# A change to a kernel

A Trainium2 kernel in raw Bass. Each change is traced through the code before it is run; then its result is given, and at the end why.

## The inputs

From the reference program:

~~~python
D_MODEL = 2048
BATCH = 1
SEQ = 256
DEPTH = 2
N_MIXERS = 2
N_HEADS = 16
HEAD_DIM = D_MODEL // N_HEADS
D_FF = 4 * D_MODEL
CONV_WIDTH = 3
Q_BLOCK = 128
N_ATTN_LAYERS = (DEPTH + 1) // 2
N_CONV_LAYERS = DEPTH // 2
N_MOD = 6
DEEPNORM_ALPHA = (2.0 * DEPTH) ** 0.25
DEEPNORM_BETA = (8.0 * DEPTH) ** -0.25
LN_EPS = 1e-5
MOD_INIT_SCALE = 0.1
kernel_name = "hybrid_stickbreak_shortconv_deepnorm_adaln"
_drawn_inputs = setup_inputs
def setup_inputs(seed: int = 0) -> dict:
    key = jax.random.key(seed)
    ks = jax.random.split(key, 20)
    d, f = D_MODEL, D_FF
    nrm = jax.random.normal
    x = nrm(ks[0], (BATCH, SEQ, d), jnp.float32)
    c = nrm(ks[1], (BATCH, d), jnp.float32)
    mod_w = nrm(ks[2], (DEPTH, d, N_MOD * d), jnp.float32) * (d ** -0.5) * MOD_INIT_SCALE
    mod_b = nrm(ks[3], (DEPTH, N_MOD * d), jnp.float32) * 0.01
    ln_g = 1.0 + 0.02 * nrm(ks[4], (DEPTH, 2, d), jnp.float32)
    ln_b = 0.02 * nrm(ks[5], (DEPTH, 2, d), jnp.float32)
    v_col_scale = jnp.concatenate([jnp.ones((2 * d,), jnp.float32),
                                   jnp.full((d,), DEEPNORM_BETA, jnp.float32)])
    attn_w_qkv = nrm(ks[6], (N_ATTN_LAYERS, d, 3 * d), jnp.float32) * (d ** -0.5) * v_col_scale
    attn_w_o = nrm(ks[7], (N_ATTN_LAYERS, d, d), jnp.float32) * (d ** -0.5) * DEEPNORM_BETA
    conv_w_in = nrm(ks[8], (N_CONV_LAYERS, d, 3 * d), jnp.float32) * (d ** -0.5)
    conv_w = nrm(ks[9], (N_CONV_LAYERS, CONV_WIDTH, d), jnp.float32) * (CONV_WIDTH ** -0.5)
    conv_b = nrm(ks[10], (N_CONV_LAYERS, d), jnp.float32) * 0.01
    conv_w_out = nrm(ks[11], (N_CONV_LAYERS, d, d), jnp.float32) * (d ** -0.5) * DEEPNORM_BETA
    mlp_w1 = nrm(ks[12], (DEPTH, d, f), jnp.float32) * (d ** -0.5) * DEEPNORM_BETA
    mlp_b1 = nrm(ks[13], (DEPTH, f), jnp.float32) * 0.01
    mlp_w2 = nrm(ks[14], (DEPTH, f, d), jnp.float32) * (f ** -0.5) * DEEPNORM_BETA
    mlp_b2 = nrm(ks[15], (DEPTH, d), jnp.float32) * 0.01
    return {"x": x, "c": c, "mod_w": mod_w, "mod_b": mod_b, "ln_g": ln_g, "ln_b": ln_b,
            "attn_w_qkv": attn_w_qkv, "attn_w_o": attn_w_o,
            "conv_w_in": conv_w_in, "conv_w": conv_w, "conv_b": conv_b, "conv_w_out": conv_w_out,
            "mlp_w1": mlp_w1, "mlp_b1": mlp_b1, "mlp_w2": mlp_w2, "mlp_b2": mlp_b2}
def setup_inputs(seed=0):
    import zlib
    import numpy as np
    out = dict(_drawn_inputs(seed))
    spreads = {}
    factors = {'mod_b': 5.646, 'conv_b': 8.0, 'mlp_b1': 8.0, 'mlp_b2': 5.372}
    for name, (base, spread) in spreads.items():
        noise = np.random.default_rng([zlib.crc32(name.encode()), seed]).standard_normal(out[name].shape)
        drawn = base * np.exp(spread * noise) if base else spread * noise
        out[name] = __import__('jax').numpy.asarray(drawn.astype(out[name].dtype))
    for name, factor in factors.items():
        out[name] = (out[name] * factor).astype(out[name].dtype)
    return out
~~~

## The kernel

This version passes the check below. Parts that the changes do not touch are left out, as marked.

~~~python
from contextlib import ExitStack
import numpy as np
import concourse.bass as bass
from concourse import mybir
F32 = mybir.dt.float32
F32R = mybir.dt.float32r
ALU = mybir.AluOpType
ACT = mybir.ActivationFunctionType
P = 128
CREDIT_RAW = 8
CREDIT_SPLIT = 4
CREDIT_BANKS = 2
CREDIT_STAGE = 2
SHIFT_M, SCALE_M, GATE_M, SHIFT_F, SCALE_F, GATE_F = range(6)
UNITS = 6
def build_trunk(nc, x, c, mod_w, mod_b, ln_g, ln_b, attn_w_qkv, attn_w_o,
                conv_w_in, conv_w, conv_b, conv_w_out, mlp_w1, mlp_b1, mlp_w2, mlp_b2, out):
    _, T, D = x.shape
    DEPTH = mod_w.shape[0]
    FF = mlp_w1.shape[2]
    KT = D // P
    TT = T // P
    HEADS = KT
    GC = 512
    GT = GC // P
    NCH = 8
    CK = KT // NCH
    NG = D // GC
    FC = FF // D
    SLOTS = 4
# ... lines 31 to 35 left out
    LNS = 2 * DEPTH
    assert DEPTH == 2 and T == 2 * P and KT == 16 and conv_w.shape[1] == 3
    W_O = 3 * NG
    W_MLP = [W_O + NG, 0]
    W_CIN = W_MLP[0] + 2 * NG * FC
    W_COUT = W_CIN + 3 * NG
    W_MLP[1] = W_COUT + NG
    W_END = W_MLP[1] + 2 * NG * FC
    W_TAIL = [W_O, W_CIN - NG, W_COUT, W_END - NG]
    N_CHUNKS = W_END * NCH
    S_CONV = NG * FC
    S_MLP = [0, S_CONV + 2 * NG]
    U_MLP = [0, NG * FC + 3 * NG]
    U_CIN = NG * FC
    UNIT_GROUPS = ([W_MLP[0] + f * 2 * NG + g for f in range(FC) for g in range(NG)]
                   + [W_CIN + i for i in range(3 * NG)]
                   + [W_MLP[1] + f * 2 * NG + g for f in range(FC) for g in range(NG)])
    QUADS = P // 32
    SWAP_DMAS = 16 * QUADS
    QUARTERS = KT // GT
# ... lines 56 to 61 stand in the diff
    CHUNKS = [(v, jj) for v, (_, _, jjs) in enumerate(VISITS) for jj in jjs]
    LAST_CHUNK = {v: n for n, (v, _) in enumerate(CHUNKS)}
    N_VISITS = len(VISITS)
    QC = QKV * PART_CH
    BANK0 = N_VISITS - W_O
    def goes_on(v):
        return LEADING <= v < 2 * LEADING or QKV + LEADING <= v < N_VISITS
    MODT = UNITS * KT
    RING = 5
    WIDE = 2 * GC
    WT = WIDE // P
    HALVES = D // WIDE
# ... lines 74 to 78 left out
    PAIRS = KT // 2
    START_TILES = 2 * PAIRS
    PART_OPS = 2 * PAIRS + 1
    def start_tiles(b):
        return slice(b * GT // 2, (b + 1) * GT // 2) if b < 2 else slice((b - 1) * GT, b * GT)
    def unit_of(b):
        return UNIT_ORDER[(b - STARTS) // HALVES], (b - STARTS) % HALVES
    def block_of(unit, half=HALVES - 1):
        return STARTS + HALVES * UNIT_ORDER.index(unit) + half
# ... lines 88 to 129 left out
    TURN_BEHIND = {5: (0,), 6: (1,), 7: (2, 3)}
# ... lines 131 to 141 left out
    def light_step(n):
        while True:
# ... lines 144 to 146 left out
            elif W_CIN <= w < W_COUT:
# ... lines 148 to 156 left out
    for n0, n1, b1 in ((N_MLP0 + 2 * NCH + 4, W_TAIL[1] * NCH + 12, block_of(UNITS + SCALE_F)),
# ... lines 158 to 163 left out
        for n in range(n0, n1):
# ... lines 165 to 167 left out
            if TILES_OF[n] and done % KT == 0:
                b = done // KT
                turn = light_step(n)
                part = light_step(turn + 1)
                TURN_AT[turn], PART_AT[part], FOLD_AT[part + 1 + NCH], MOD_AT[part + 8] = b, b, b, b
                if is_gate(b):
                    LINE_AT[part + 9 + NCH], ROW_AT[part + 11 + NCH] = b, b
# ... lines 175 to 182 left out
    V_LNB = V_LNG + LNS * KT
    V_CW = V_LNB + LNS * KT
# ... lines 185 to 188 left out
    with ctx:
        def sb(name, shape, dt=F32):
            return ctx.enter_context(nc.sbuf_tensor(name, shape, dt))
        def sem(name):
            return ctx.enter_context(nc.semaphore(name))
        with ExitStack() as early:
            q_t = early.enter_context(nc.sbuf_tensor("q_t", [P, KT, T], F32))
            k_t = early.enter_context(nc.sbuf_tensor("k_t", [P, KT, T], F32))
            v_tok = early.enter_context(nc.sbuf_tensor("v_tok", [P, TT, D], F32))
            early.enter_context(nc.sbuf_tensor("under_res", [P, TT, D], F32))
        with ExitStack() as early:
            early.enter_context(nc.sbuf_tensor("under_hid", [P, 2, KT, T], F32R))
            spare_high = early.enter_context(nc.sbuf_tensor("spare_high", [P, SPARES, CK, GC], F32R))
            spare_low = early.enter_context(nc.sbuf_tensor("spare_low", [P, SPARES, CK, GC], F32R))
# ... lines 203 to 205 left out
        res = sb("res", [P, TT, D])
        h_high = sb("h_high", [P, KT, T], F32R)
        h_low = sb("h_low", [P, KT, T], F32R)
        raw = sb("raw", [P, NCH, CK, GC])
        w_high = sb("w_high", [P, SLOTS, CK, GC], F32R)
        w_low = sb("w_low", [P, SLOTS, CK, GC], F32R)
        mod_raw = sb("mod_raw", [P, RING, WIDE])
        mod_acc = sb("mod_acc", [P, 2, WIDE])
        gate_row = sb("gate_row", [P, D])
# ... lines 215 to 232 left out
        coef = sb("coef", [P, LNS - 1, 3, KT])
# ... lines 234 to 238 left out
        stats = sb("stats", [P, TT, NG, 6])
# ... lines 240 to 244 left out
        moments = sb("moments", [P, TT, 2])
# ... lines 246 to 249 left out
        bank = [ctx.enter_context(nc.psum_tensor(f"bank{i}", [P, 512], F32)) for i in range(8)]
        mod_ps = bank[4]
        z_ps = [bank[(5, 6, 7, 0)[s % 4]] for s in range(HEADS - 1)] + [bank[4]]
        o_ps = [bank[2][:, 0:T], bank[3][:, 0:T]]
        x_ps = [bank[5], bank[6], bank[7], bank[4]]
        gate_ps = [bank[4], bank[7]]
        def turned_sums(b):
            return bank[4], bank[1 if b == HEADS_BLOCK else 7]
        c_ps = bank[5][:, 0:KT]
        def start_ps(v):
            return bank[2 * (v % 2)], bank[2 * (v % 2) + 1]
        def x_in_ps(k):
            return bank[5 + k % GT // 2][:, T * (k % 2):T * (k % 2 + 1)]
        def h0_pieces(b):
            if b == 0:
                return [(slice(k, k + 1), stage[:, 0, k:k + 1]) for k in range(GT // 2)]
# ... lines 266 to 271 left out
        c_turned = sem("c_turned")
        small_in = sem("small_in")
        x_in = sem("x_in")
        gate_in = sem("gate_in")
        rows_in = sem("rows_in")
        y_in = sem("y_in")
        consts = sem("consts")
        raw_in = [sem(f"raw_in{j}") for j in range(NCH)]
        mod_in = [sem(f"mod_in{r}") for r in range(RING)]
        raw_used = sem("raw_used")
        high_done = sem("high_done")
        chunk_mult = sem("chunk_mult")
        banks_free = sem("banks_free")
# ... lines 285 to 290 stand in the diff
        pads = sem("pads")
        hidden_high = sem("hidden_high")
        squared = sem("squared")
        mod_chain = sem("mod_chain")
        gate_upper = sem("gate_upper")
        gate_split = sem("gate_split")
        mod_sums = sem("mod_sums")
        mod_reduced = sem("mod_reduced")
        mod_done = sem("mod_done")
        gate_done = sem("gate_done")
        biases_in = sem("biases_in")
        mod_turned = sem("mod_turned")
# ... lines 303 to 307 left out
        gate_rows = sem("gate_rows")
# ... lines 309 to 324 left out
        ln_stat = sem("ln_stat")
        ln_chain = sem("ln_chain")
# ... lines 327 to 354 left out
        END = W_END - NG + NG - 1
        LAST = [w + NG - 1 for w in W_TAIL[:LNS - 1]]
        FIRST = [w + NG for w in W_TAIL[:LNS - 1]]
# ... lines 358 to 364 left out
        def free_after(n):
            w, j = divmod(n, NCH)
            if w == END:
# ... lines 368 to 373 left out
        def chunk_slots(n):
            if n // NCH == END and n % NCH < SLOTS:
                halves = [t[:, :, :].rearrange("p k t -> p (k t)").rearrange("p (s c n) -> p s c n", s=SLOTS, c=CK)
                          for t in (h_high, h_low)]
                return halves[0][:, n % SLOTS], halves[1][:, n % SLOTS]
            slot = slot_of(n)
            if slot >= SLOTS:
                return spare_high[:, slot - SLOTS], spare_low[:, slot - SLOTS]
            return w_high[:, slot], w_low[:, slot]
# ... lines 383 to 386 left out
        scaled = flat(gated[:, :, :])[:, 0:TT * GC].rearrange("p (t n) -> p t n", t=TT)
# ... lines 388 to 392 left out
        def turned_h(q):
            return sig_rows[:, q * GC:(q + 1) * GC].rearrange("p (m t) -> p m t", m=GT)
        def cols(g):
            return slice(g * GC, (g + 1) * GC)
        def toks(t):
            return slice(t * P, (t + 1) * P)
        block = ctx.enter_context(nc.Block())
        @block.sync
        def _(sp_):
            mod_units = mod_rows[0].rearrange("p k (u n) -> p k u n", n=D)
            def weights(w):
                if w < W_MLP[0]:
                    return wo_rows, 0, (w - W_O) * GC
                if W_CIN <= w < W_COUT:
                    n, g = divmod(w - W_CIN, NG)
                    return cin_rows, 0, (1, 2, 0)[n] * D + g * GC
                if W_COUT <= w < W_MLP[1]:
                    return cout_rows, 0, (w - W_COUT) * GC
                layer = int(w >= W_MLP[1])
                f, g = divmod(w - W_MLP[layer], 2 * NG)
                if g < NG:
                    return w1_rows[layer], 0, f * D + g * GC
                return w2_rows[layer], f * KT, (g - NG) * GC
            def load_chunk(n):
                if n < N_O:
                    v, jj = CHUNKS[n]
                    r, g, _ = VISITS[v]
                    k = r * GT + CK * jj
                    src = qkv_rows[:, k:k + CK, g * GC:(g + 1) * GC]
                else:
                    rows, k0, col = weights(n // NCH)
                    k = k0 + CK * (n % NCH)
                    src = rows[:, k:k + CK, col:col + GC]
                sp_.wait_ge(raw_used, n + 1)
                sp_.dma_start(raw[:, n % NCH, :, :], src).then_inc(raw_in[n % NCH], 16)
            def load_tiles(i0, i1):
                for i in range(i0, i1):
# ... lines 430 to 432 left out
                    if b == 0:
                        part, pair = divmod(i, PAIRS)
# ... lines 435 to 438 left out
                    elif b < QUARTERS:
                        sp_.dma_start(mod_raw[:, i % RING, :].rearrange("p (a n) -> p a n", a=2),
                                      mod_units[:, k, 0:2, b * GC:(b + 1) * GC]).then_inc(mod_in[i % RING], 16)
                    else:
                        unit, half = unit_of(b + 1)
# ... lines 444 to 448 left out
            sp_.dma_start(res[:, :, 0:GC], x_rows[:, :, 0:GC]).then_inc(x_in, 16)
# ... lines 450 to 454 left out
            for n in range(FIRST_STEP, N_HEADS + AHEAD):
                load_chunk(n)
                if n == X_LOAD:
                    sp_.dma_start(res[:, :, GC:D], x_rows[:, :, GC:D]).then_inc(x_in, 16)
# ... lines 459 to 486 left out
            def load_row(b):
                i = gates_turned(b) - 1
                sp_.wait_ge(line_out, 16 * (i + 1))
                sp_.wait_ge(banks_free, BANK0 + CREDIT_BANKS + W_TAIL[i // HALVES] + NG)
# ... lines 491 to 510 left out
            for t in range(TT):
                for q in range(NG) if t < TT - 1 else (2, 1, 0, 3):
# ... lines 513 to 518 left out
                    sp_.dma_start(o_rows[:, t, cols(q)], res[:, t, cols(q)]).then_inc(out_dma, 16)
            sp_.wait_ge(out_dma, 16 * NG * TT)
        @block.gpsimd
        def _(pool):
# ... lines 523 to 540 left out
            def coefficients(n):
                half = n % 2
# ... lines 543 to 559 left out
            for q in BY_POOL:
                rows = res[:, TT - 1, cols(q)]
                pool.wait_ge(rows_in, 32 * LNS)
                pool.wait_ge(out_scaled, 1)
                pool.tensor_tensor(rows, rows, b_last[:, cols(q)], ALU.add).then_inc(out_pool, 1)
        COEF_DONE = [4 * (n + 1) for n in range(LNS - 1)]
        @block.scalar
        def _(act):
# ... lines 568 to 576 left out
            for b, parts in enumerate(batches):
                row = 0 if b else KT
                for part in parts:
                    n = part.shape[0]
                    act.dma_start(vrow[row:row + n, b, :], part).then_inc(small_in, 16)
# ... lines 582 to 586 left out
            act.activation(vec[:, 0:V_CW], bank[7][:, 0:V_CW], ACT.Copy).then_inc(turned_out, 1)
            act.activation(vec[:, V_CW:V_ALL], bank[6][:, 0:V_ALL - V_CW], ACT.Copy).then_inc(turned_out, 1)
            def load_gate_biases():
                for i, unit in enumerate(GATES):
                    col = unit % UNITS * D
                    src = mod_b[unit // UNITS, col:col + D]
# ... lines 593 to 595 left out
                    else:
                        act.dma_start(gate_row[:, :], src.partition_broadcast(P)).then_inc(gate_in, 16)
# ... lines 598 to 605 left out
            def high(n):
# ... lines 607 to 613 left out
                act.wait_ge(chunk_mult, free_after(n) + 1 + CREDIT_SPLIT)
                act.activation(chunk_slots(n)[0], raw[:, n % NCH], ACT.Copy).then_inc(high_done, 1)
            def highs(w, late=None, first=SLOTS, late_at=SLOTS + 2):
# ... lines 617 to 622 left out
                act.wait_ge(chunk_mult, w * NCH + (CREDIT_SPLIT + NCH))
# ... lines 624 to 633 left out
            def visit_banks(v):
                r, g, _ = VISITS[v]
                if g >= QK:
                    rows = v_tok[:, :, cols(g - QK)]
                    return [(start_ps(v)[t][:, :], rows[:, t, :]) for t in range(TT)]
                rows = flat((q_t, k_t)[g // NG][:, g % NG * GT:(g % NG + 1) * GT, :])
                return [(start_ps(v)[b][:, :], rows[:, b * 2 * T:(b + 1) * 2 * T]) for b in range(2)]
            def take_out(v):
                act.wait_ge(chunk_mult, LAST_CHUNK[v] + 1 + CREDIT_SPLIT)
# ... lines 643 to 652 left out
            def make_h0(b):
                act.wait_ge(cond_dve, b + 4)
                act.wait_ge(turned, 5 + max(b, 1))
                for ks, rows in h0_pieces(b):
# ... lines 657 to 660 left out
                    act.activation(h_high[:, ks, :], rows, ACT.Copy).then_inc(h0_high, 1)
# ... lines 662 to 715 left out
            def root(n, t):
                i = n * TT + t
                var, r = roots[:, t, 0:1], roots[:, t, 1:2]
                act.wait_ge(ln_chain, 5 * i + 2)
# ... lines 720 to 797 left out
            act.wait_ge(ln_chain, 5 * (n * TT + t) + 5)
# ... lines 799 to 803 left out
            for q in BY_PE:
                act.wait_ge(out_mult, q + 1)
                act.activation(res[:, t, cols(q)], bank[4 + q][:, :], ACT.Copy).then_inc(out_copied, 1)
        @block.vector
        def _(dve):
            dve.nop().then_inc(raw_used, CREDIT_RAW)
            dve.nop().then_inc(post_done, CREDIT_STAGE)
            dve.wait_ge(cond_act, 1)
            dve.tensor_scalar(cond[:, 0, :], cond[:, 0, :], 1.0, None, ALU.add).then_inc(cond_dve, 1)
# ... lines 813 to 815 left out
            dve.tensor_tensor(cond[:, 1, :], cond[:, 0, :], c_ps, ALU.mult).then_inc(cond_dve, 1)
            dve.wait_ge(cond_dve, 3)
            def add_tiles(i0, i1):
                for i in range(i0, i1):
                    b, k = divmod(i, KT)
                    rows = mod_raw[:, i % RING, :]
                    dve.wait_ge(mod_in[i % RING], tile_loaded(i))
                    if b == 0:
                        part, pair = divmod(i, PAIRS)
                        sums = [mod_acc[:, part, 0:GC], mod_acc[:, part, GC:WIDE]]
                        for a in range(2):
                            k = 2 * pair + a
                            if pair == 0:
                                dve.tensor_scalar(sums[a], rows[:, a * GC:(a + 1) * GC], cond[:, 1, k:k + 1], None,
                                                  ALU.mult).then_inc(mod_chain, 1)
                            else:
                                dve.wait_ge(mod_chain, chained(i - 1) - 1 + a)
                                dve.scalar_tensor_tensor(out=sums[a], in0=rows[:, a * GC:(a + 1) * GC],
                                                         scalar=cond[:, 1, k:k + 1], in1=sums[a],
                                                         op0=ALU.mult, op1=ALU.add).then_inc(mod_chain, 1)
                        if pair == PAIRS - 1:
                            dve.wait_ge(mod_chain, chained(i))
                            dve.tensor_tensor(sums[0], sums[0], sums[1], ALU.add).then_inc(mod_chain, 1)
                        continue
                    acc = mod_acc[:, (b + 1) % 2, :]
                    if k == 0:
                        dve.tensor_scalar(acc, rows, cond[:, 1, k:k + 1], None, ALU.mult).then_inc(mod_chain, 1)
                    else:
                        dve.wait_ge(mod_chain, chained(i - 1))
                        dve.scalar_tensor_tensor(out=acc, in0=rows, scalar=cond[:, 1, k:k + 1], in1=acc,
                                                 op0=ALU.mult, op1=ALU.add).then_inc(mod_chain, 1)
            def write_block(b):
                dve.wait_ge(mod_sums, b + 1)
                if not is_gate(b) and b > 1:
                    for i, ps in enumerate(turned_sums(b)):
                        dve.tensor_reduce(sums[:, i * GT:(i + 1) * GT], ps[:, :].rearrange("p (m n) -> p m n", m=GT),
                                          mybir.AxisListType.X, ALU.add).then_inc(mod_reduced, 1)
                    dve.wait_ge(mod_reduced, 2 * reduced(b))
                if b < STARTS:
# ... lines 855 to 857 left out
                    for part, unit in ((0, SHIFT_M), (1, SCALE_M)):
                        t = unit * KT + ks.start
                        dve.tensor_tensor(mod[:, t:t + n], (sums if b > 1 else mod_ps)[:, n * part:n * (part + 1)],
                                          vec[:, V_MODB + t:V_MODB + t + n], ALU.add).then_inc(mod_done, 1)
# ... lines 862 to 865 left out
                unit, half = unit_of(b)
                if is_gate(b):
                    dve.wait_ge(gate_in, 16 * (GATES.index(unit) + 1))
                    for i in range(2):
                        row = gate_row[:, half * WIDE + i * GC:half * WIDE + (i + 1) * GC]
                        dve.tensor_tensor(row, row, gate_ps[i][:, :], ALU.add).then_inc(gate_done, 1)
                    return
                t = unit * KT + half * WT
                dve.tensor_tensor(mod[:, t:t + WT], sums[:, 0:WT], vec[:, V_MODB + t:V_MODB + t + WT],
                                  ALU.add).then_inc(mod_done, 1)
# ... lines 876 to 884 left out
            def sum_parts(b):
                dve.wait_ge(mod_turned, b - TURNED + 1)
                dve.tensor_reduce(part_sums[:, :], turned_parts[:, :].rearrange("p (n j) -> p n j", j=32),
                                  mybir.AxisListType.X, ALU.add).then_inc(parts_summed, 1)
            def finish_sums(b):
                i = b - TURNED
                unit, half = unit_of(b)
                dve.wait_ge(fold_in, 16 * QUADS * (i + 1))
                dve.tensor_reduce(sums[:, 0:WT], folded[:, :, :].rearrange("p a m -> p m a"),
                                  mybir.AxisListType.X, ALU.add).then_inc(fold_used, 1)
                dve.wait_ge(fold_used, i + 1)
                if is_gate(b):
# ... lines 897 to 899 left out
                    dve.tensor_tensor(gate_cols[:, :], sums[:, 0:WT], gate_bias[:, GATES.index(unit) - 1, half],
                                      ALU.add).then_inc(gate_formed, 1)
                    return
                t = unit * KT + half * WT
                dve.tensor_tensor(mod[:, t:t + WT], sums[:, 0:WT], vec[:, V_MODB + t:V_MODB + t + WT],
                                  ALU.add).then_inc(mod_done, 1)
            def gate_ready(n):
                if n:
                    dve.wait_ge(gate_rows, 16 * HALVES * n)
                else:
                    dve.wait_ge(gate_done, 2 * HALVES)
            def low_h0(b):
                pieces = h0_pieces(b)
                for i, (ks, rows) in enumerate(pieces):
                    dve.wait_ge(h0_high, H0_PIECES[b] - len(pieces) + i + 1)
                    dve.tensor_tensor(h_low[:, ks, :], rows, h_high[:, ks, :].bitcast(F32), ALU.subtract
                                      ).then_inc(h0_done, 1)
            def low(n):
                dve.wait_ge(high_done, n + 1)
                high, low_ = chunk_slots(n)
                dve.tensor_tensor(low_, raw[:, n % NCH], high.bitcast(F32), ALU.subtract).then_inc(raw_used, 1)
            def step(n):
                low(n)
# ... lines 923 to 949 left out
            low(0)
            low_h0(0)
            for n in range(1, LEADING):
                add_tiles(start_tile(n), start_tile(n + 1))
                low(n)
# ... lines 955 to 959 left out
            def softplus(s):
# ... lines 961 to 963 left out
                dve.scalar_tensor_tensor(out=sp[s % 3], in0=z_ps[s][:, 0:ZC], scalar=0.0,
                                         in1=soft[s % 2], op0=ALU.max, op1=ALU.add).then_inc(att_sp, 1)
# ... lines 966 to 970 left out
            for s in range(LEAD, STEPS + 1):
# ... lines 972 to 980 left out
                add_tiles(head_tile, head_tile + HEAD_TILES.get(s, 0))
                head_tile += HEAD_TILES.get(s, 0)
            def take(n, g, t):
                w = W_TAIL[n] + g
                if g == NG - 1 and t == 0:
                    dve.wait_ge(half_mult, n + 1)
                else:
                    dve.wait_ge(chunk_mult, w * NCH + CREDIT_SPLIT + NCH)
                gate_ready(n)
                ins = dve.scalar_tensor_tensor(out=scaled[:, t, :], in0=gate_row[:, cols(g)], scalar=1.0,
                                               in1=bank[2 * (g % 2) + t][:, :], op0=ALU.add, op1=ALU.mult)
                if t == 0:
                    ins.then_inc(ln_tmp, 1)
                    dve.wait_ge(ln_tmp, n * NG + g + 1)
                else:
                    ins.then_inc(banks_free, 1)
                    dve.wait_ge(banks_free, BANK0 + CREDIT_BANKS + w + 1)
                rows = res[:, t, cols(g)]
                if n % 2 == 0:
                    ins = dve.scalar_tensor_tensor(out=rows, in0=rows, scalar=ALPHA, in1=scaled[:, t, :],
                                                   op0=ALU.mult, op1=ALU.add)
                else:
                    ins = dve.tensor_tensor(rows, rows, scaled[:, t, :], ALU.add)
# ... lines 1004 to 1016 stand in the diff
                dve.wait_ge(ln_chain, first + 2)
            def newton(n, t):
                first = 5 * (n * TT + t)
                var, r, a = (roots[:, t, i:i + 1] for i in range(3))
                dve.wait_ge(root_act, 2 * (n * TT + t + 1))
                dve.scalar_tensor_tensor(out=a, in0=r, scalar=r, in1=var, op0=ALU.mult, op1=ALU.mult
                                         ).then_inc(ln_chain, 1)
                dve.wait_ge(ln_chain, first + 3)
                dve.tensor_scalar(a, a, -0.5, 1.5, ALU.mult, ALU.add).then_inc(ln_chain, 1)
                dve.wait_ge(ln_chain, first + 4)
                dve.tensor_tensor(r, r, a, ALU.mult).then_inc(ln_chain, 1)
                dve.wait_ge(ln_chain, first + 5)
            def normalise(n, t, q):
                dve.tensor_scalar(res[:, t, cols(q)], res[:, t, cols(q)], moments[:, t, 0:1], roots[:, t, 1:2],
                                  ALU.subtract, ALU.mult).then_inc(xn_done, 1)
            def low_h(n, t, q):
                dve.wait_ge(h_high_done, h_highs(n, t, q))
                hs = slice(q * GT, (q + 1) * GT)
                dve.tensor_tensor(h_low[:, hs, toks(t)], turned_h(q), h_high[:, hs, toks(t)].bitcast(F32),
                                  ALU.subtract).then_inc(h_done, 1)
            def residual(n, i):
                rows = res[:, i // HALVES % TT, i % HALVES * WIDE:(i % HALVES + 1) * WIDE]
                part = slice(i % HALVES * WIDE, (i % HALVES + 1) * WIDE)
                dve.wait_ge(rows_in, 32 * (n + 1))
                dve.wait_ge(xn_turned, (n + 1) * TT * NG)
                if i < TT * HALVES:
                    ins = dve.tensor_tensor(rows, rows, g_row[:, part], ALU.mult)
                else:
                    dve.wait_ge(res_done, 2 * TT * HALVES * n + i - TT * HALVES + 1)
                    ins = dve.tensor_tensor(rows, rows, b_row[:, part], ALU.add)
                ins.then_inc(res_done, 1)
            def tail(n, before=None):
                w0 = W_TAIL[n]
# ... lines 1050 to 1052 left out
                for j in range(SLOTS, NCH):
                    step(last + j)
                    if j == (HELD - 1 if n < LNS - 1 else NCH - 1):
                        take_both(n, NG - 2)
                take(n, NG - 1, 0)
                if n == LNS - 1:
# ... lines 1059 to 1068 left out
                take(n, NG - 1, 1)
# ... lines 1070 to 1086 left out
            def turn_quads(u):
# ... lines 1088 to 1090 left out
                dve.wait_ge(chunk_mult, w * NCH + CREDIT_SPLIT + NCH)
                for t in range(TT):
                    ins = dve.transpose(turned_quads.rearrange("p c (m t s) -> p t m c s", m=GT, t=TT)[:, t],
                                        bank[2 * (u % 2) + t][:, :].rearrange("p (m s c) -> p m c s", m=GT, c=QUADS))
                ins.then_inc(banks_free, 1)
            def turned_hidden(layer, f, g):
                dve.wait_ge(hidden_high, f * NG + g + layer * NG * FC + 1)
                high = hid_high[:, g * GT:(g + 1) * GT, :].bitcast(F32)
                dve.tensor_tensor(by_quads(hid_low[:, g * GT:(g + 1) * GT, :]), feat, by_quads(high), ALU.subtract
                                  ).then_inc(post_done, 1)
            def gather(layer, g):
                n = 2 * layer + 1
                gate_ready(n)
                for t in range(TT):
                    rows = res[:, t, cols(g)]
                    dve.scalar_tensor_tensor(out=scaled[:, t, :], in0=gate_row[:, cols(g)], scalar=1.0,
                                             in1=y_tok[:, t, cols(g)], op0=ALU.add, op1=ALU.mult
                                             ).then_inc(pre_tmp, 1)
                    dve.wait_ge(pre_tmp, (layer * NG + g) * TT + t + 1)
                    dve.scalar_tensor_tensor(out=rows, in0=rows, scalar=ALPHA, in1=scaled[:, t, :],
                                             op0=ALU.mult, op1=ALU.add)
# ... lines 1112 to 1120 left out
            def down_group(layer, f, g):
# ... lines 1122 to 1124 left out
                dve.wait_ge(chunk_mult, w * NCH + CREDIT_SPLIT + NCH)
                for t in range(TT):
                    yt = y_tok[:, t, cols(g)]
                    ins = dve.tensor_tensor(yt, yt, bank[2 * (g % 2) + t][:, :], ALU.add)
# ... lines 1129 to 1138 left out
            def turned_conv(i):
# ... lines 1140 to 1145 left out
                if i >= 2 * NG:
                    hg = hid_high[:, g * GT:(g + 1) * GT, :]
                    dve.tensor_tensor(feat, feat, by_quads(y[:, g * GT:(g + 1) * GT, :]), ALU.mult).then_inc(conv_c, 1)
# ... lines 1149 to 1157 left out
                for m in range(GT):
                    ins = dve.tensor_tensor(gated[:, m, 2:T + 2].rearrange("p (t a s) -> p t a s", t=TT, a=QUADS),
                                            feat[:, m * TT:(m + 1) * TT],
                                            y[:, g * GT + m, :].rearrange("p (t a s) -> p t a s", t=TT, a=QUADS),
                                            ALU.mult)
                ins.then_inc(conv_step, 1)
                steps_ = 1 + 2 * GT
                for tap in (2, 1, 0):
                    for m in range(GT):
# ... lines 1167 to 1169 left out
                        src = gated[:, m, tap:tap + T]
                        dve.wait_ge(conv_step, g * steps_ + (1 if tap == 2 else 1 + (1 - tap) * GT + m + 1))
                        if tap == 2:
                            dve.tensor_scalar(yt, src, vec[:, at:at + 1], vec[:, cb:cb + 1], ALU.mult,
                                              ALU.add).then_inc(conv_step, 1)
                        else:
                            ins = dve.scalar_tensor_tensor(out=yt, in0=src, scalar=vec[:, at:at + 1], in1=yt,
                                                           op0=ALU.mult, op1=ALU.add)
                            if tap == 1:
                                ins.then_inc(conv_step, 1)
                ins.then_inc(post_done, 1)
            for i in range(3 * NG):
                steps(W_CIN + i, None, (lambda: turned_conv(i - 1)) if i else None, SLOTS + 2,
                      (lambda k: residual(1, k)) if i == 1 else None, SLOTS if i else NCH)
                turn_quads(U_CIN + i)
            tail(2, lambda: turned_conv(3 * NG - 1))
            mlp(1)
            n = LNS - 1
# ... lines 1188 to 1194 stand in the diff
                    rows = res[:, t, cols(q)]
                    dve.scalar_tensor_tensor(out=rows, in0=rows, scalar=mean, in1=g_last[:, cols(q)],
                                             op0=ALU.subtract, op1=ALU.mult).then_inc(out_mean, 1)
                    if q == 0:
                        newton(n, t)
                    if t == TT - 1 and q in BY_PE + BY_POOL:
                        continue
                    dve.wait_ge(out_mean, t * NG + q + 1)
                    dve.scalar_tensor_tensor(out=rows, in0=rows, scalar=r, in1=b_last[:, cols(q)],
                                             op0=ALU.mult, op1=ALU.add).then_inc(out_done, 1)
        @block.tensor
        def _(pe):
            pe.nop().then_inc(chunk_mult, CREDIT_SPLIT)
# ... lines 1208 to 1211 left out
            rows = [KT + MODT, MODT, 2 * LNS * KT, 4 * KT, DEPTH * FF // P]
            at = [0, KT + MODT, V_LNG, 0, V_B1 - V_CW]
            for b, n in enumerate(rows):
                dst = bank[7 if b < 3 else 6]
                pe.transpose(dst[:, at[b]:at[b] + n], vrow[0:n, b, :], ident[0:n, 0:n]).then_inc(turned, 1)
            def turn_x(q):
# ... lines 1218 to 1223 left out
                for k in range(GT * q, GT * (q + 1)):
                    for t in range(TT):
                        ins = pe.transpose(x_in_ps(k)[:, toks(t)], res[:, t, k * P:(k + 1) * P], ident[:])
                ins.then_inc(turned, 1)
            turn_x(0)
            def feature_row(dsts, k, wh, wl, first, last):
                for m in range(GT):
                    c = slice(m * P, (m + 1) * P)
                    dst = dsts[m // 2][:, T * (m % 2):T * (m % 2 + 1)]
                    pe.matmul(dst, wh[:, c], h_high[:, k, :], start=first and m % 2 == 0, stop=False,
                              skip_group_check=True)
                    pe.matmul(dst, wh[:, c], h_low[:, k, :], start=False, stop=False, skip_group_check=True)
                    ins = pe.matmul(dst, wl[:, c], h_high[:, k, :], start=False, stop=last,
                                    skip_group_check=True)
                return ins
            def token_row(par, t, k, wh, wl, high, low, first, last):
                dst, c = bank[2 * par + t][:, :], slice(t * P, (t + 1) * P)
                pe.matmul(dst, high[:, k, c], wh, start=first, stop=False, skip_group_check=True)
                pe.matmul(dst, high[:, k, c], wl, start=False, stop=False, skip_group_check=True)
                return pe.matmul(dst, low[:, k, c], wh, start=False, stop=last, skip_group_check=True)
            def token_high(par, t, k, wh, wl, high):
                dst, c = bank[2 * par + t][:, :], slice(t * P, (t + 1) * P)
                pe.matmul(dst, high[:, k, c], wh, start=False, stop=False, skip_group_check=True)
                pe.matmul(dst, high[:, k, c], wl, start=False, stop=False, skip_group_check=True)
            def token_low(par, t, k, wh, low):
                return pe.matmul(bank[2 * par + t][:, :], low[:, k, t * P:(t + 1) * P], wh, start=False,
                                 stop=k == KT - 1, skip_group_check=True)
            def sum_mod(b):
# ... lines 1252 to 1256 left out
                if is_gate(b):
                    for i in range(2):
                        pe.matmul(gate_ps[i][:, :], ones[:], gate_high[:, cols(i)], start=True, stop=False)
                        ins = pe.matmul(gate_ps[i][:, :], ones[:], gate_low[:, cols(i)], start=False, stop=True)
                elif b > 1:
                    for t in range(WT):
                        dst = turned_sums(b)[t // GT][:, t % GT * P:(t % GT + 1) * P]
                        ins = pe.transpose(dst, acc[:, t * P:(t + 1) * P], ident[:])
# ... lines 1265 to 1273 left out
            def scores(s):
# ... lines 1275 to 1277 left out
                elif s >= 4:
                    pe.wait_ge(att_a, s - 3)
                pe.matmul(z[:, 0:T], k_t[:, s, 0:P], q_t[:, s, :], start=True, stop=False,
                          skip_group_check=True)
                pe.matmul(z[:, T:ZC], k_t[:, s, P:T], q_t[:, s, P:T], start=False, stop=False,
                          skip_group_check=True)
                pe.matmul(z[:, 0:ZC].rearrange("p (b q) -> p b q", b=3)[:, 0:3:2, :], masked[:],
                          neg_tri[:].unsqueeze(1).broadcast_to([P, 2, P]), start=False, stop=True,
                          skip_group_check=True).then_inc(att_z, 1)
            def sums(a):
                z, m = z_ps[a], sp[a % 3]
                pe.wait_ge(att_sp, a + 1)
                pe.matmul(z[:, 0:T], neg_tri[:].bitcast(F32), m[:, 0:T], start=False, stop=False, skip_group_check=True)
                pe.matmul(z[:, P:T], neg_ones[:], m[:, T:ZC], start=False, stop=False, skip_group_check=True)
                pe.matmul(z[:, T:ZC], neg_tri[:].bitcast(F32), m[:, T:ZC], start=False, stop=True,
                          skip_group_check=True).then_inc(att_cum, 1)
            def output(o):
                dst = o_ps[o % 2]
# ... lines 1296 to 1300 left out
                pe.matmul(dst, v_tok[:, 0, o * P:(o + 1) * P], probs[:, o % 3, 0:T],
                          start=True, stop=False, skip_group_check=True)
                pe.matmul(dst[:, P:T], v_tok[:, 1, o * P:(o + 1) * P], probs[:, o % 3, T:ZC],
                          start=False, stop=True, skip_group_check=True).then_inc(att_o, 1)
            sum_mod(0)
            for n, (v, jj) in enumerate(CHUNKS):
# ... lines 1307 to 1309 left out
                pe.wait_ge(raw_used, CREDIT_RAW + n + 1)
                wh, wl = w_high[:, n % SLOTS], w_low[:, n % SLOTS]
                for kk in range(CK):
                    k = CK * jj + kk
                    pe.wait_ge(h0_done, k + 1 if r == 0 and jj == 0 else H0_PIECES[r + 1])
                    begins, ends = r == 0 and k == 0, k == GT - 1
                    if g < QK:
                        ins = feature_row(start_ps(v), r * GT + k, wh[:, kk, :], wl[:, kk, :], begins, ends)
                    else:
                        for t in range(TT):
                            ins = token_row(v % 2, t, r * GT + k, wh[:, kk, :], wl[:, kk, :], h_high, h_low,
                                            begins, ends)
                ins.then_inc(chunk_mult, 1)
# ... lines 1323 to 1326 left out
                    turn_x(n // QC + 1)
                if n in SCORES_AT:
                    if SCORES_AT[n] == LEAD - 1:
                        sums(0)
                        pe.wait_ge(mod_reduced, 2 * reduced(HEADS_BLOCK - 1))
                    scores(SCORES_AT[n])
            pe.wait_ge(banks_free, BANK0 + CREDIT_BANKS + W_O - 1)
            def chunk(w, par, j, tiles, high, low):
                pe.wait_ge(raw_used, w * NCH + CREDIT_RAW + j + 1)
                wh, wl = chunk_slots(w * NCH + j)
                for kk in range(CK):
                    for t in tiles:
# ... lines 1339 to 1344 stand in the diff
                for j in range(whole):
                    if ready:
                        ready(j)
                    chunk(w, par, j, range(TT), high, low).then_inc(chunk_mult, 1)
                    sum_after(w * NCH + j)
                for j in range(whole, NCH):
                    ready_high(j)
                    pe.wait_ge(raw_used, w * NCH + CREDIT_RAW + j + 1)
                    wh, wl = chunk_slots(w * NCH + j)
                    for kk in range(CK):
                        for t in range(TT):
                            token_high(par, t, CK * j + kk, wh[:, kk, :], wl[:, kk, :], high)
                for j in range(whole, NCH):
                    ready(j)
                    wh, wl = chunk_slots(w * NCH + j)
                    for kk in range(CK):
                        for t in range(TT):
                            ins = token_low(par, t, CK * j + kk, wh[:, kk, :], low)
                    ins.then_inc(chunk_mult, 1)
                    sum_after(w * NCH + j)
            def last_group(n, par, high, low, ready=None):
                w = W_TAIL[n] + NG - 1
                pe.wait_ge(banks_free, w + BANK0 + 1)
                alone = 0 if w == END else NCH - HELD
                for j in range(alone):
                    if ready:
                        ready(j)
                    chunk(w, par, j, range(TT), high, low).then_inc(chunk_mult, 1)
                    sum_after(w * NCH + j)
                for j in range(alone, NCH):
                    if ready:
# ... lines 1376 to 1385 stand in the diff
                    pe.wait_ge(xn_done, i + 1)
                    if i >= NG:
                        pe.wait_ge(x_free, i - NG + 1)
                    for m in range(GT):
                        at = (q * GT + m) * P
                        ins = pe.transpose(x_ps[i % NG][:, m * P:(m + 1) * P], res[:, t, at:at + P], ident[:])
                    ins.then_inc(xn_turned, 1)
            def first_group(n):
                w = W_TAIL[n] + NG
                pe.wait_ge(banks_free, w + BANK0 + 1)
                for t in range(TT):
                    for j in range(SLOTS):
                        pe.wait_ge(h_done, h_lows(n, t, j * CK // GT))
                        ins = chunk(w, 0, j, (t,), h_high, h_low)
                        if t:
                            ins.then_inc(chunk_mult, 1)
                        elif j == SLOTS - 2:
                            turn_xn(n, 1, range(NG))
                for j in range(SLOTS, NCH):
                    pe.wait_ge(h_done, h_lows(n, 1, j * CK // GT))
                    chunk(w, 0, j, range(TT), h_high, h_low).then_inc(chunk_mult, 1)
# ... lines 1407 to 1417 left out
            def o_ready(j):
                pe.wait_ge(att_lo, CK * (j + 1))
# ... lines 1420 to 1423 left out
            def tail(n, high, low, ready, first_ready, ready_high=None):
                w0 = W_TAIL[n]
                for g in range(NG - 1):
                    group(w0 + g, g % 2, high, low, ready if g else first_ready, None if g else ready_high)
                last_group(n, (NG - 1) % 2, high, low, ready)
                if n < LNS - 1:
                    first_group(n)
            def mlp(layer):
                w0, s0 = W_MLP[layer], S_MLP[layer]
                for f in range(FC):
# ... lines 1434 to 1437 left out
                    def ready(j):
                        pe.wait_ge(post_done, sf + CREDIT_STAGE + CK * j // GT + 1)
                    def ready_high(j):
                        pe.wait_ge(hidden_high, (layer * FC + f) * NG + CK * j // GT + 1)
# ... lines 1442 to 1449 left out
            def conv_ready(j):
                pe.wait_ge(post_done, CREDIT_STAGE + S_CONV + NG + CK * j // GT + 1)
            def conv_ready_high(j):
                pe.wait_ge(conv_c, 2 * (CK * j // GT + 1))
            tail(2, hid_high, hid_low, conv_ready, conv_ready, conv_ready_high)
            mlp(1)
            pe.wait_ge(rows_in, 32 * LNS)
            for q in BY_PE:
                pe.matmul(bank[4 + q][:, :], ident[:], b_last[:, cols(q)], start=True, stop=False)
            pe.wait_ge(diag_done, 1)
            for q in BY_PE:
                pe.wait_ge(out_mean, (TT - 1) * NG + q + 1)
                pe.matmul(bank[4 + q][:, :], root_diag, res[:, TT - 1, cols(q)], start=False, stop=True
# ... lines 1463 to 1479 left out
~~~

## The check

Each version is built for the chip and then run in the instruction-level simulator with its race detector on. The run must end, and the outputs must be finite and agree with the reference within bounds. A version can fail by a data race, a semaphore race, a deadlock, NaN or inf, wrong values, a read of memory that it has not written, or a refusal by the build. The simulator fills memory that was never written with NaN and refuses most reads of bytes that still belong to an earlier tile.

## Change 1, to the kernel above

~~~diff
--- before.py
+++ after.py
@@ -56,6 +56,7 @@
     PART_CH = GT // CK
     QK, QKV = 2 * NG, 3 * NG
     LEADING = 6
+    SPLIT_CH = 3
     VISITS = ([(0, g, (0,)) for g in range(LEADING)] + [(0, g, (1,)) for g in range(LEADING)]
               + [(0, g, (0, 1)) for g in range(LEADING, QKV)]
               + [(r, g, (0, 1)) for r in range(1, QUARTERS) for g in range(QKV)])
@@ -285,6 +286,10 @@
         parts_out = sem("parts_out")
         post_done = sem("post_done")
         half_mult = sem("half_mult")
+        last_half = sem("last_half")
+        last_tmp = sem("last_tmp")
+        last_res = sem("last_res")
+        last_stat = sem("last_stat")
         swapped = sem("swapped")
         y_copied = sem("y_copied")
         lifted = sem("lifted")
@@ -1004,13 +1009,38 @@
                 ins.then_inc(ln_res, 1)
                 dve.wait_ge(ln_res, (n * NG + g) * TT + t + 1)
                 dve.bn_stats(stats[:, t, g, :], rows).then_inc(ln_stat, 1)
+            def take_halves():
+                n, g, t = LNS - 1, NG - 1, TT - 1
+                left, right = slice(0, GC // 2), slice(GC // 2, GC)
+                whole = bank[2 * (g % 2) + t]
+                for i, (c, src) in enumerate(((left, whole[:, left]), (right, whole[:, right]),
+                                              (right, bank[5][:, left]))):
+                    if i < 2:
+                        dve.wait_ge(last_half, 1)
+                        gate_ready(n)
+                    else:
+                        dve.wait_ge(chunk_mult, (W_TAIL[n] + g) * NCH + CREDIT_SPLIT + NCH)
+                    dve.scalar_tensor_tensor(out=scaled[:, t, c], in0=gate_row[:, cols(g)][:, c], scalar=1.0,
+                                             in1=src, op0=ALU.add, op1=ALU.mult).then_inc(last_tmp, 1)
+                    dve.wait_ge(last_tmp, i + 1)
+                    rows = res[:, t, cols(g)][:, c]
+                    dve.tensor_tensor(rows, rows, scaled[:, t, c], ALU.add).then_inc(last_res, 1)
+                    dve.wait_ge(last_res, i + 1)
+                    if i == 0:
+                        dve.bn_stats(stats[:, t, g, :], rows).then_inc(last_stat, 1)
+                    elif i == 2:
+                        dve.bn_stats(stats[:, t - 1, NG - 1, :], rows).then_inc(ln_stat, 1)
             def take_both(n, g):
                 for t in range(TT):
                     take(n, g, t)
             def variance(n, t):
                 first = 5 * (n * TT + t)
                 dve.wait_ge(ln_stat, (n + 1) * NG * TT - (TT - 1 - t))
-                dve.bn_aggr(moments[:, t, :], stats[:, t].rearrange("p g s -> p (g s)")).then_inc(ln_chain, 1)
+                pieces = stats[:, :, :, :].rearrange("p t g s -> p (t g s)")[:, t * NG * 6:(t + 1) * NG * 6]
+                if n == LNS - 1 and t == TT - 1:
+                    pieces = stats[:, :, :, :].rearrange("p t g s -> p (t g s)")[:, (t * NG - 1) * 6:(t + 1) * NG * 6]
+                    dve.wait_ge(last_stat, 1)
+                dve.bn_aggr(moments[:, t, :], pieces).then_inc(ln_chain, 1)
                 dve.wait_ge(ln_chain, first + 1)
                 dve.tensor_scalar(roots[:, t, 0:1], moments[:, t, 1:2], EPS, 1.0, ALU.add, ALU.mult
                                   ).then_inc(ln_chain, 1)
@@ -1188,7 +1218,7 @@
             dve.wait_ge(rows_in, 32 * LNS)
             for t in range(TT):
                 if t:
-                    take(n, NG - 1, t)
+                    take_halves()
                 variance(n, t)
                 mean, r = moments[:, t, 0:1], roots[:, t, 1:2]
                 for q in range(NG):
@@ -1339,6 +1369,20 @@
                         k = CK * j + kk
                         ins = token_row(par, t, k, wh[:, kk, :], wl[:, kk, :], high, low, k == 0, k == KT - 1)
                 return ins
+            def chunk_half(w, par, j, half, high, low):
+                pe.wait_ge(raw_used, w * NCH + CREDIT_RAW + j + 1)
+                wh, wl = chunk_slots(w * NCH + j)
+                t, c = TT - 1, slice(half * GC // 2, (half + 1) * GC // 2)
+                dst = bank[5][:, 0:GC // 2] if half else bank[2 * par + t][:, c]
+                toks_ = slice(t * P, (t + 1) * P)
+                for kk in range(CK):
+                    k = CK * j + kk
+                    pe.matmul(dst, high[:, k, toks_], wh[:, kk, c], start=half == 1 and k == KT - CK * SPLIT_CH,
+                              stop=False, skip_group_check=True)
+                    pe.matmul(dst, high[:, k, toks_], wl[:, kk, c], start=False, stop=False, skip_group_check=True)
+                    ins = pe.matmul(dst, low[:, k, toks_], wh[:, kk, c], start=False, stop=k == KT - 1,
+                                    skip_group_check=True)
+                return ins
             def group(w, par, high, low, ready=None, ready_high=None):
                 pe.wait_ge(banks_free, w + BANK0 + 1)
                 whole = NCH - PART_CH if ready_high else NCH
@@ -1376,10 +1420,20 @@
                         ready(j)
                     ins = chunk(w, par, j, (0,), high, low)
                 ins.then_inc(half_mult, 1)
+                if w == END:
+                    for j in range(NCH - SPLIT_CH):
+                        chunk(w, par, j, (1,), high, low).then_inc(chunk_mult, 1)
+                    for half in range(2):
+                        for j in range(NCH - SPLIT_CH, NCH):
+                            ins = chunk_half(w, par, j, half, high, low)
+                            if half:
+                                ins.then_inc(chunk_mult, 1)
+                        if not half:
+                            ins.then_inc(last_half, 1)
+                    return
                 for j in range(alone, NCH):
                     chunk(w, par, j, (1,), high, low).then_inc(chunk_mult, 1)
-                    if n < LNS - 1:
-                        turn_xn(n, 0, TURN_BEHIND.get(j, ()))
+                    turn_xn(n, 0, TURN_BEHIND.get(j, ()))
             def turn_xn(n, t, parts):
                 for q in parts:
                     i = (n * TT + t) * NG + q
~~~

### Trace

1. Hunks in order.
- Constants: `SPLIT_CH = 3` is added.
- Semaphores: `last_half`, `last_tmp`, `last_res` and `last_stat` are added.
- DVE: `take_halves()` is added. It touches banks 3 and 5, `scaled[:, 1]`, `res[:, 1]`, `stats[:, 1, 3]` and `stats[:, 0, 3]`. `variance` now flattens `stats`, and the final case takes five records.
- DVE end: `take(n, NG - 1, t)` becomes `take_halves()` for t = 1.
- PE: `chunk_half` is added, writing bank 3 left or bank 5 left.
- PE `last_group`: a branch for `w == END` is added, and the `if n < LNS - 1` guard is dropped after it.

2. Constants. D = 2048, GC = 512, NG = 4, KT = 16, NCH = 8, CK = 2, LNS = 4. For END, `par` is `(NG - 1) % 2` = 1, so t = 0 goes to bank 2 and t = 1 to bank 3. DVE's `whole = bank[2 * (g % 2) + t]` with g = 3, t = 1 is also bank 3. The names agree.

3. PE loop by hand. `alone` is 0, so j = 0..7 runs for t = 0 and `half_mult` rises. Then j = 0..4 runs t = 1 over all 512 columns, k = 0..9, with `start` at k = 0. Half 0 runs j = 5, 6, 7 (k = 10..15) into bank 3 columns 0:256, always `start=False`. Half 1 runs the same k into bank 5 columns 0:256, with `start=half == 1 and k == KT - CK * SPLIT_CH`, that is k = 10, which is j = 5, kk = 0.
Are all products present once? Left: k 0..15 in bank 3. Right: k 0..9 in bank 3 and k 10..15 in bank 5. Yes.

4. Accumulation bits. The Trainium skill's PSUM page says `first_mm` clears the bits of the whole bank in the written quadrants, and a later matmul adds where the bit is set. In bank 3 the k = 0 matmul covers all 512 columns, so half 0 adds. In bank 5 the start matmul covers all 128 partitions and 256 columns, and the following ones add. The start on bank 5 cannot clear bank 3. The right half of bank 3 never sees `stop=True`; that page says `last_mm` acts as a plain flag, and every matmul has `skip_group_check=True`. Closed.

5. Operand legality. The moving operand `wh[:, kk, c]` is 256 columns of float32r, with the output 1 KiB inside one bank. Lengths match the stationary `high[:, k, toks_]` of 128 columns. DVE reads one PSUM tensor per instruction, with `gate_row` in SBUF.

6. `chunk_mult` count. Formerly t = 1 gave 8 increments. Now it is 5 from `chunk` and 3 from `if half: ins.then_inc(chunk_mult, 1)`. The wait `(W_TAIL[n] + g) * NCH + CREDIT_SPLIT + NCH` needs the eighth, which is the last bank 5 matmul. Closed. `last_half` rises once, on the last half-0 matmul; TensorE matmuls complete in program order by the skill, so it covers all bank 3 writes.

7. Does DVE read a bank while PE writes it? For i = 0 and 1 DVE reads bank 3 after `last_half`, while PE writes bank 5. For i = 2 it reads bank 5 after its last product. Earlier, `take(n, NG - 1, 0)` reads bank 2 while PE writes bank 3. Up to here nothing collides.

8. What does PE write next? After `mlp(1)` comes `pe.wait_ge(rows_in, 32 * LNS)`, then `pe.matmul(bank[4 + q][:, :], ident[:], b_last[:, cols(q)], start=True, stop=False)` for q in `BY_PE`. No wait on DVE's bank 5 read stands between. If q = 1 were in `BY_PE`, this would overwrite bank 5 while `take_halves` reads it. The definition of `BY_PE` is left out. The evidence: ACT waits `out_mult` at `q + 1`, which fits a set that begins at 0. The final stores go `(2, 1, 0, 3)`; DVE runs q upward, so with q = 2 and 3 on DVE, 1 on GpSimd and 0 on PE the order reads as readiness order. That fits `BY_PE` = (0,), bank 4 only, but (0, 1) is not excluded. This stays open as a risk.

9. Earlier users of bank 5. `x_ps[0]` is bank 5, last written by `turn_xn` in `last_group(2)` and `first_group(2)`. Its contents become `h_high` and `h_low` before the layer-1 MLP matmuls, which `first_group` gates on `h_done`; `low_h` itself waits `h_high_done`. END is far behind those. Printed `turned_sums` and `gate_ps` name banks 4, 7 and 1. No printed later bank 5 user appears besides step 8.

10. `take_halves` arithmetic. n = 3 is odd, and `take` in that case adds without ALPHA; the new lines do `tensor_tensor(rows, rows, scaled, ALU.add)`. The right half receives `(gate + 1) * bank3` and then `(gate + 1) * bank5`, which sums to the whole product by linearity. The `gate_row` slice is `cols(3)` and then the half, matching `res`.

11. Same-engine hazards. Each product increments `last_tmp` and the add waits `i + 1`: 1, 2, 3. Each add increments `last_res` and the next work waits `i + 1`. At i = 2 rewriting `scaled` right follows `last_res` 2, so the read at i = 1 is finished. `bn_stats` at i = 0 reads left after `last_res` 1, and at i = 2 reads right after 3. Closed by `dve.wait_ge(last_res, i + 1)`.

12. Statistics. `bn_stats` at i = 0 writes `stats[:, 1, 3]` over 256 values; at i = 2 `stats[:, t - 1, NG - 1, :]` is `stats[:, 0, 3]`. Was that still needed for t = 0? `variance(3, 0)` ran earlier and ends with waits on `ln_chain` `first + 1` and `first + 2`, so its aggregate had completed. The new slice is `(4 - 1) * 6 : 8 * 6` = 18:48, which is records [0,3], [1,0], [1,1], [1,2], [1,3]: 256 + 512 * 3 + 256 = 2048 values. Would unequal lengths spoil the aggregate? The Trainium skill does not say how the aggregate weights records; six values per record leave room for counts beside means and variances, and a count-weighted merge gives the right result. An unweighted merge would give the two halves too much weight. The first reading is far likelier.

13. Waits before `bn_aggr`. `ln_stat` must reach 4 * 4 * 2 = 32 for t = 1: 31 earlier plus the i = 2 increment. `last_stat` covers the left record. Records g = 0..2 of t = 1 were counted among the 31. For n < 3 the flat slice 0:24 or 24:48 equals the old one.

14. Removed increments. The final `take` no longer raises `banks_free` or `ln_res`. Among the printed waits on `banks_free`, `load_row` uses `W_TAIL[i // HALVES] + NG`, needed for replacing gates after tails 0 to 2; the final tail has no successor. `ln_res` is waited only inside `take` in the printed lines. No wait is stranded there.

15. Dropped guard. The END branch ends in `return`, and END belongs to n = LNS - 1 alone, so `turn_xn` in the second loop still runs only for n < 3.

16. Weighing. Counts, flags and hazards close. The riskiest new access is DVE's read of `bank[5][:, left]`; `chunk_mult` orders it after its producer, and the following PE preload is harmless provided `BY_PE` is bank 4 only, which the store order favours. The forecast is a pass, with a bank 5 race as the main alternative.

Verdict before the run: it passes the check (chance of passing: 73 in 100).

### Result

The version passed the check. It also gave the right result on a Trainium2 chip.

## Why change 1 passed

A near version failed with a data race:

~~~text
PsumBankConflict: PSUM bank conflict (core 0): DVE READ(bank3) and the earlier PE WRITE(bank3) both use PSUM bank 3, partitions 0-31, and nothing orders them: the earlier instruction is PE instruction #10330 and engine DVE is only synchronized with PE instructions through #10318.
Prior Instruction I-22282 :  PE Matmult out=[dt.float32@bank3_set+256:[[512, 128], [1, 256]]] in=[dt.float32r@w_high_set+3840:[[4096, 128], [1, 256]], dt.float32r@hid_low_set+3968:[[4096, 128], [1, 128]]] start_tensor_calc=False stop_tensor_calc=True tile_size=(128, 128) tile_position=(0, 0)  update:S[chunk_mult]++1
[cut]
~~~

From that version to this one (the hunks that bear on the fault; 4 others are left out):

~~~diff
--- before.py
+++ after.py
@@ -1009,24 +1010,25 @@
                 dve.wait_ge(ln_res, (n * NG + g) * TT + t + 1)
                 dve.bn_stats(stats[:, t, g, :], rows).then_inc(ln_stat, 1)
-            def take_half(half):
+            def take_halves():
                 n, g, t = LNS - 1, NG - 1, TT - 1
-                c = slice(g * GC + half * GC // 2, g * GC + (half + 1) * GC // 2)
-                part = slice(half * GC // 2, (half + 1) * GC // 2)
-                if half:
-                    dve.wait_ge(chunk_mult, (W_TAIL[n] + g) * NCH + CREDIT_SPLIT + NCH)
-                else:
-                    dve.wait_ge(last_half, 1)
-                    gate_ready(n)
-                dve.scalar_tensor_tensor(out=scaled[:, t, part], in0=gate_row[:, c], scalar=1.0,
-                                         in1=bank[2 * (g % 2) + t][:, part], op0=ALU.add, op1=ALU.mult
-                                         ).then_inc(last_tmp, 1)
-                dve.wait_ge(last_tmp, half + 1)
-                rows = res[:, t, c]
-                dve.tensor_tensor(rows, rows, scaled[:, t, part], ALU.add).then_inc(last_res, 1)
-                dve.wait_ge(last_res, half + 1)
-                if half:
-                    dve.bn_stats(stats[:, t - 1, NG - 1, :], rows).then_inc(ln_stat, 1)
-                else:
-                    dve.bn_stats(stats[:, t, g, :], rows).then_inc(last_tmp, 1)
+                left, right = slice(0, GC // 2), slice(GC // 2, GC)
+                whole = bank[2 * (g % 2) + t]
+                for i, (c, src) in enumerate(((left, whole[:, left]), (right, whole[:, right]),
+                                              (right, bank[5][:, left]))):
+                    if i < 2:
+                        dve.wait_ge(last_half, 1)
+                        gate_ready(n)
+                    else:
+                        dve.wait_ge(chunk_mult, (W_TAIL[n] + g) * NCH + CREDIT_SPLIT + NCH)
+                    dve.scalar_tensor_tensor(out=scaled[:, t, c], in0=gate_row[:, cols(g)][:, c], scalar=1.0,
+                                             in1=src, op0=ALU.add, op1=ALU.mult).then_inc(last_tmp, 1)
+                    dve.wait_ge(last_tmp, i + 1)
+                    rows = res[:, t, cols(g)][:, c]
+                    dve.tensor_tensor(rows, rows, scaled[:, t, c], ALU.add).then_inc(last_res, 1)
+                    dve.wait_ge(last_res, i + 1)
+                    if i == 0:
+                        dve.bn_stats(stats[:, t, g, :], rows).then_inc(last_stat, 1)
+                    elif i == 2:
+                        dve.bn_stats(stats[:, t - 1, NG - 1, :], rows).then_inc(ln_stat, 1)
             def take_both(n, g):
                 for t in range(TT):
@@ -1373,8 +1374,10 @@
                 wh, wl = chunk_slots(w * NCH + j)
                 t, c = TT - 1, slice(half * GC // 2, (half + 1) * GC // 2)
-                dst, toks_ = bank[2 * par + t][:, c], slice(t * P, (t + 1) * P)
+                dst = bank[5][:, 0:GC // 2] if half else bank[2 * par + t][:, c]
+                toks_ = slice(t * P, (t + 1) * P)
                 for kk in range(CK):
                     k = CK * j + kk
-                    pe.matmul(dst, high[:, k, toks_], wh[:, kk, c], start=False, stop=False, skip_group_check=True)
+                    pe.matmul(dst, high[:, k, toks_], wh[:, kk, c], start=half == 1 and k == KT - CK * SPLIT_CH,
+                              stop=False, skip_group_check=True)
                     pe.matmul(dst, high[:, k, toks_], wl[:, kk, c], start=False, stop=False, skip_group_check=True)
                     ins = pe.matmul(dst, low[:, k, toks_], wh[:, kk, c], start=False, stop=k == KT - 1,
~~~

The place most likely to break is DVE starting on the last group's second token tile while PE still works on it. `last_half` rises after half 0's last matmul, and DVE then reads bank 3. PE goes straight on with half 1. The line that keeps the two apart is `dst = bank[5][:, 0:GC // 2] if half else bank[2 * par + t][:, c]`: half 1's products go to bank 5, and DVE reads that bank only after `chunk_mult` reaches `(W_TAIL[n] + g) * NCH + CREDIT_SPLIT + NCH`.

The near version had `dst, toks_ = bank[2 * par + t][:, c]` for both halves. Its message names a DVE READ of bank3 against a PE Matmult at `bank3_set+256`, 256 columns, stop true, updating `chunk_mult`: the right half. DVE was synchronized only through #10318, and the write was #10330. The columns were disjoint, yet the bank and partitions 0-31 were shared. The rule is on the PSUM skill page: order engines by bank and quadrant, not by address.

Bank 5 starts clean through `start=half == 1 and k == KT - CK * SPLIT_CH`, k = 10. DVE adds the right half's two partial sums one after the other, which linearity allows.

The trace in hindsight. The forecast was right, and step 7 decided it: DVE reads bank 3 "while PE writes bank 5". Steps 3, 4 and 6 support it; recounted, right has k 0..9 in bank 3 and 10..15 in bank 5, and `chunk_mult` gets 5 + 3 = 8. Step 8 rested on the left-out `BY_PE`; the simulator pass settles that no unordered bank 5 pair was found there. Step 9's list of bank 5 users was limited to printed lines. Step 12 left the weighting of 256- and 512-value records open; the correct result in the simulator and on the chip shows agreement within the bounds, which does not pin the exact weighting.

To carry over. When a PSUM result is split so that one engine reads a part while TensorE writes the rest, check that the parts lie in different banks or quadrants, since disjoint columns do not suffice; then check the start flag and final wait of the new bank.
